# A change to a kernel

A Trainium2 kernel in raw Bass. Each change is traced through the code before it is run; then its result is given, and at the end why.

## The inputs

From the reference program:

~~~python
D_MODEL = 1024
BATCH = 1
SEQ = 512
DEPTH = 1
DEC_BATCH = 8
DEC_SEQ = 1
PAST_LEN = 1024
PAGE_SIZE = 128
LRU_WIDTH = D_MODEL
LRU_BLOCKS = 16
LRU_BLOCK = LRU_WIDTH // LRU_BLOCKS
CONV_W = 4
LRU_C = 8.0
N_HEADS = 16
N_KV = 4
GROUP = N_HEADS // N_KV
HEAD_DIM = 64
WINDOW = 128
NEG_INF = -1e30
N_GROUPS = 4
EXPERTS_PER_GROUP = 8
N_EXPERTS = N_GROUPS * EXPERTS_PER_GROUP
TOP_K = 2
EXPERT_FF = D_MODEL // 2
MOE_BLOCK = 128
ALPHA = (2 * DEPTH) ** 0.25
BETA = (8 * DEPTH) ** -0.25
LN_EPS = 1e-5
SPLITS = (LRU_WIDTH, LRU_WIDTH, N_HEADS * HEAD_DIM, N_KV * HEAD_DIM, N_KV * HEAD_DIM, D_MODEL, D_MODEL)
IN_WIDTH = sum(SPLITS)
kernel_name = "hawk_swa_sink_hiermoe_deepnorm_step"
~~~

The reference program's inputs, by name, type and shape:

~~~text
x_prompt: float32 [1, 512, 1024]
x_sample: float32 [8, 1, 1024]
cache_k: float32 [8, 128, 4, 64]
cache_v: float32 [8, 128, 4, 64]
state_conv: float32 [8, 3, 1024]
state_lru_h: float32 [8, 1024]
w_in: float32 [1024, 5632]
b_in: float32 [5632]
w_conv: float32 [4, 1024]
b_conv: float32 [1024]
w_rg: float32 [16, 64, 64]
b_rg: float32 [16, 64]
w_ig: float32 [16, 64, 64]
b_ig: float32 [16, 64]
lru_lambda: float32 [1024]
sinks: float32 [16]
w_lru_out: float32 [1024, 1024]
w_attn_out: float32 [1024, 1024]
w_o: float32 [1024, 1024]
ln1_g: float32 [1024]
ln1_b: float32 [1024]
w_group: float32 [1024, 4]
b_group: float32 [4]
w_router: float32 [1024, 32]
b_router: float32 [32]
w_gate: float32 [32, 1024, 512]
w_up: float32 [32, 1024, 512]
w_down: float32 [32, 512, 1024]
ln2_g: float32 [1024]
ln2_b: float32 [1024]
~~~

## The kernel

This version passes the check below. Parts that the changes do not touch are left out, as marked.

~~~python
from contextlib import ExitStack
import concourse.bass as bass
from concourse import mybir
F32 = mybir.dt.float32
F32R = mybir.dt.float32r
BF16 = mybir.dt.bfloat16
U32 = mybir.dt.uint32
I32 = mybir.dt.int32
ALU = mybir.AluOpType
ACT = mybir.ActivationFunctionType
AX = mybir.AxisListType
P = 128
D = 1024
KT = D // P
SEQ = 512
NS = 8
T = SEQ + NS
HT = T // 2
TT = 5
ROWS = [P, P, P, P, NS]
CONV = 4
NQ, NKV, GRP, HD, WIN = 16, 4, 4, 64, 128
NB = SEQ // WIN
# ... lines 24 to 33 left out
XPW = 3 + SEQ + NS * CONV
XCW = XPW - 3
XS = SEQ + 3
BODY = 6
# ... lines 38 to 43 stand in the diff
         + [("gl", i) for i in range(4, 8)] + [("lo", i) for i in range(4, 8)]
         + [("ga", i) for i in range(4)] + [("ao", i) for i in range(4)]
         + [("ga", i) for i in range(4, 8)] + [("ao", i) for i in range(4, 8)]
         + [("wo", i) for i in range(8)])
NT = len(TILES)
FIRST = {kind: min(t for t in range(NT) if TILES[t][0] == kind) for kind in dict(TILES)}
W_IN_COL = {"lx": 0, "ly": D, "q": 2 * D, "k": 3 * D, "v": 3 * D + 256, "gl": 3 * D + 512, "ga": 4 * D + 512}
BROW = {"lx": 0, "ly": 8, "q": 16, "k": 24, "v": 26, "gl": 28, "ga": 36}
R_WCONV, R_BCONV, R_BRG, R_BIG, R_LAM, NVEC = 44, 76, 84, 92, 100, 108
LAST = {"lx": "act", "k": "act", "v": "act", "q": "act", "ly": "act", "gl": "act", "ga": "act",
        "lo": "dve", "ao": "dve", "wo": "act"}
AFTER = {}
def _place(t, *steps):
# ... lines 57 to 77 stand in the diff
    STEPS += AFTER.get(_t, [])
def build(nc, A, O):
    ctx = ExitStack()
    with ctx:
        base = 16512
        def at(name, shape, dt, off):
            return nc.alloc_sbuf_tensor_at(name, shape, dt, offset=base + off)
        def sem(name):
            return ctx.enter_context(nc.semaphore(name))
        KB2 = T * 4
        oA, oB, oC, oD = 0, 33280, 67328, 102144
        oE, oF, oG, oH, oI, oJ = 126720, 139136, 147456, 172032, 188416, 204800
# ... lines 90 to 92 left out
        attH = at("attH", [P, 8, T], F32R, oB)
        vT = at("vT", [P, 2, T], F32, oB + 6 * KB2)
        gT = at("gT", [P, 8, XCW], F32, oB + 8 * KB2)
        attL = at("attL", [P, 8, T], F32R, oB + 8 * KB2)
# ... lines 97 to 102 left out
        vec = at("vec", [NVEC, P], F32, oC + 4096 * 5)
        st = at("st", [32, D], F32, oC + 4096 * 6)
        xp = at("xp", [P, 8, XPW], F32, oD)
# ... lines 106 to 111 left out
        vtok = at("vtok", [P, NB, 256], F32, oE + 4 * KB2)
# ... lines 113 to 115 left out
        oc = at("oc", [XPW - SEQ, D], F32, oF)
        qz = at("qz", [P, 16, 32], F32, oF)
# ... lines 118 to 125 stand in the diff
        kwin = at("kwin", [P, 256], F32, oI + 12288)
        snew = at("snew", [NS, 512], F32, oI + 13312)
# ... lines 128 to 135 stand in the diff
        colh = at("colh", [P, 16], F32, oJ + 1984)
        sk8 = at("sk8", [P, NQ], F32, oJ + 2048)
# ... lines 138 to 141 left out
        lam = at("lam", [P, 4, 8], F32, oJ + 2496)
# ... lines 143 to 212 left out
        pair = [ctx.enter_context(nc.psum_tensor(f"ps{n}", [P, 2, 512], F32)) for n in range(4)]
        flat = [p[:, :, :].rearrange("p a b -> p (a b)") for p in pair]
        bank = [pair[n // 2][:, n % 2, :] for n in range(8)]
# ... lines 216 to 219 left out
        s_vec, s_st, s_wg, s_snk, s_snr = sem("vec_loaded"), sem("state_loaded"), sem("gate_w_loaded"), sem("sinks_loaded"), sem("row_sinks_loaded")
# ... lines 221 to 225 left out
        s_vT, s_col = sem("vectors_transposed"), sem("vectors_in_columns")
        s_stT, s_stc = sem("states_transposed"), sem("states_placed")
        s_cf = sem("decay_ready")
        s_lamE = sem("lambda_exp")
        s_lam = sem("lambda_ready")
        s_hi, s_lo = sem("w_hi"), sem("w_lo")
        s_proj = sem("tile_projected")
# ... lines 233 to 235 left out
        s_sig = sem("gates_activated")
# ... lines 237 to 242 left out
        s_ocT, s_ocv, s_ohT, s_ohv = sem("conv_state_T"), sem("conv_state"), sem("h_T"), sem("h_state")
        s_kv_out = sem("kv_stored")
        s_oc_out, s_oh_out = sem("conv_stored"), sem("h_stored")
        s_copy = sem("cache_copied")
        s_ck, s_cv_ld = sem("cache_k_loaded"), sem("cache_v_loaded")
        s_sc, s_ttr, s_nm = sem("scores"), sem("scores_masked"), sem("neg_max")
        s_ex, s_nrm = sem("exps"), sem("probs")
        s_tr, s_pa, s_pd = sem("probs_T"), sem("probs_T_by_act"), sem("probs_T_by_dve")
        s_pv, s_atth, s_attl = sem("attended"), sem("att_hi"), sem("att_lo")
        s_skT, s_ska, s_skd = sem("cache_T"), sem("cache_T_act"), sem("cache_T_dve")
        s_qz, s_ss, s_sm, s_se, s_sn = sem("sample_q"), sem("sample_scores"), sem("sample_max"), sem("sample_exp"), sem("sample_probs")
        s_spT, s_spc, s_spv, s_sah, s_sal = sem("sample_pT"), sem("sample_pT_copied"), sem("sample_pv"), sem("sample_att_hi"), sem("sample_att_lo")
# ... lines 255 to 275 left out
        s_z2, s_sd2, s_y2, s_y3 = sem("ln2_stats"), sem("ln2_root"), sem("ln2_scaled"), sem("y_ready")
        s_yo = [sem(f"y_stored{n}") for n in range(2)]
# ... lines 278 to 284 stand in the diff
        def emptied(t):
# ... lines 286 to 301 stand in the diff
            return ap[:, SEQ + 3:XCW + 3:CONV] if False else ap[:, XS:XCW:CONV]
        NUNIT = len(_UNITS)
        def uses(i, c, r):
# ... lines 305 to 325 stand in the diff
            w_ao = A["w_attn_out"].rearrange("(P a h c) n -> P a c h n", P=2, a=2, h=4)
            w_o = A["w_o"].rearrange("(k p) n -> p k n", p=P)
            def half_chunk(hc):
# ... lines 329 to 340 stand in the diff
                            sp.dma_start(dst[a * HD:(a + 1) * HD, 4 * p2:4 * p2 + 4, :],
                                         w_ao[p2, a, :, :, i * P:i * P + 256]).then_inc(s, 16)
                else:
# ... lines 344 to 353 stand in the diff
                blocks = src.rearrange("(k a) i j -> a i k j", a=2)
                for a in range(2):
                    sp.dma_start(dst[a * HD:(a + 1) * HD, :, a * HD:(a + 1) * HD], blocks[a, :, :, :]).then_inc(s_wg, 16)
            sp.dma_start(sk8[:, :], A["sinks"].rearrange("(a n) -> a n", a=1).to_broadcast([P, NQ])).then_inc(s_snk, 16)
            def chunk(c, e, j):
                n = 3 * j + c
                if c < 2:
                    src = A["w_gate" if c == 0 else "w_up"][bass.ds(e, 1), :, :]
                    src = src.rearrange("e (h p j) f -> p (e h) (j f)", h=2, p=P)
                    dst = slot[n][:, :, :].rearrange("p (h j) f -> p h (j f)", h=2)
                else:
                    src = A["w_down"][bass.ds(e, 1), :, :].rearrange("e (p j) d -> p (e j d)", p=P)
                    dst = slot[n][:, :, :].rearrange("p a b -> p (a b)")
                sp.dma_start(dst, src).then_inc(s_wx[n], 16)
            for hc in range(2, NT // 2):
                half_chunk(hc)
                if hc == 30:
                    sp.wait_ge(s_proj, 56)
                    chunk(0, 0, 0)
                    chunk(1, 0, 0)
                if hc == 32:
                    sp.wait_ge(s_proj, 60)
                    chunk(2, 0, 0)
                    chunk(0, 1, 1)
            sp.wait_ge(s_pv, NUNIT)
            for dst, src in ((lnG, A["ln1_g"]), (lnB, A["ln1_b"])):
                sp.dma_start(dst[:, :], src.rearrange("(a n) -> a n", a=1).to_broadcast([P, D])).then_inc(s_ln, 16)
            sp.wait_ge(s_rec, 8)
            sp.dma_start(wr[:, :, 0:NG], A["w_group"].rearrange("(k p) n -> p k n", p=P)).then_inc(s_ln, 16)
            sp.dma_start(wr[:, :, NG:], A["w_router"].rearrange("(k p) n -> p k n", p=P)).then_inc(s_ln, 16)
            sp.dma_start(rb[:, 0:NG], A["b_group"].rearrange("(a n) -> a n", a=1).to_broadcast([P, NG])).then_inc(s_ln, 16)
# ... lines 385 to 441 left out
            for n in range(TT):
# ... lines 443 to 446 left out
                dst = O["y_prompt"][0, n * P:(n + 1) * P, :] if n < 4 else O["y_sample"][:, 0, :]
# ... lines 448 to 615 left out
        def _(pe):
            mm = nc.tensor.matmul
            def passes(out_of, hi, lo, rhs_h, rhs_l):
                last = None
                for k in range(KT):
                    for n, (w, x) in enumerate(((hi, rhs_h), (hi, rhs_l), (lo, rhs_h))):
                        for a in range(2):
                            last = mm(out_of[:, a, 0:HT], w[:, k, :], x[:, k, a * HT:(a + 1) * HT],
                                      start=(k == 0 and n == 0), stop=(k == KT - 1 and n == 2))
                return last
            pe.wait_ge(s_cst, 3)
            for n in range(TT):
                r = ROWS[n]
                pe.wait_ge(s_x[n], 16)
                if n >= 2:
                    pe.wait_ge(s_xl, n - 1)
# ... lines 632 to 644 stand in the diff
                if t == 0:
                    pe.wait_ge(s_xl, TT)
                if kind == "lo" and i == 0:
                    pe.wait_ge(s_rec, 8)
                if kind == "ao" and i == 0:
                    pe.wait_ge(s_attl, NUNIT)
# ... lines 651 to 653 left out
                    pe.wait_ge(s_mg, 8)
                pe.wait_ge(s_hi, t + 1)
# ... lines 656 to 662 stand in the diff
                    pe.wait_ge(s_stc, 2)
                    pe.wait_ge(s_col, 1)
                else:
                    pe.wait_ge(s_sig, 3 * i - 1)
# ... lines 667 to 672 left out
            def kv():
                pe.wait_ge(s_sig, 3 * 7 + 2)
                pe.wait_ge(*emptied(11))
# ... lines 676 to 683 left out
            def conv_state():
                pe.wait_ge(s_kvd, 2)
                for k in range(KT):
                    last = nc.tensor.transpose(flat[2][0:XPW - SEQ, k * P:(k + 1) * P], xp[:, k, SEQ:XPW], ident[:, :])
# ... lines 688 to 695 stand in the diff
            def scores(u, par):
                p2, n = _UNITS[u]
                if par == 0:
                    if u == 0:
# ... lines 700 to 708 stand in the diff
                for h in range(GRP):
                    last = mm(pair[2][:, h // 2, (h % 2) * 256 + lo:(h % 2) * 256 + 256], qT[:, 4 * p2 + h, n * P:(n + 1) * P],
                              kz[:, p2, par, (n - 1) * P + lo:(n + 1) * P], start=True, stop=True)
                last.then_inc(s_sc, 1)
            def probs_t(u, par):
                p2, n = _UNITS[u]
                pe.wait_ge(s_nrm, 4 * (2 * u + par + 1))
                m = 2 * u + par
                if m == 0:
                    pe.wait_ge(s_kva, 1)
# ... lines 719 to 724 stand in the diff
                for kt in range(2):
                    if n == 0 and kt == 0:
                        continue
                    for h in range(GRP):
                        to = 6 + (kt if n else h // 2)
                        last = nc.tensor.transpose(bank[to][:, h * P:(h + 1) * P], sS[par][:, h, kt * P:(kt + 1) * P], ident[:, :])
# ... lines 731 to 749 stand in the diff
                    pe.wait_ge(s_skd, 1)
                for b in range(4 * r, 4 * r + 4):
                    for p2 in range(2):
                        last = nc.tensor.transpose(bank[6 + p2][:, (b % 4) * P:(b % 4 + 1) * P], cK[:, b, p2 * P:(p2 + 1) * P], ident[:, :])
                last.then_inc(s_skT, 1)
            def sample_scores():
# ... lines 756 to 758 left out
                pe.wait_ge(s_ohv, 2)
                for m in range(16):
                    last = mm(bank[4][32 * (m % 4):32 * (m % 4) + 32, (m // 4) * P:(m // 4 + 1) * P], qz[:, m, :],
                              kS[:, m % 2, m // 2, :], start=True, stop=True)
# ... lines 763 to 771 stand in the diff
                pe.wait_ge(s_cv_ld, 32)
                for m in range(16):
                    last = mm(bank[6][:, m * 8:(m + 1) * 8], cV[:, m // 2, (m % 2) * P:(m % 2 + 1) * P],
                              pTs[:, m // 4, 32 * (m % 4):32 * (m % 4) + 8], start=True, stop=True)
                last.then_inc(s_spv, 1)
            for step in STEPS:
                what, args = step[0], step[1:]
# ... lines 779 to 918 left out
                    pe.wait_ge(s_ov["h"], i + 1)
                    product_down(bank[5], hT[0], slot[2], s_ov["y"])
# ... lines 921 to 926 stand in the diff
                sc.activation(xTh[:, :, n * P:n * P + r], flat[n % 2].rearrange("p (k c) -> p k c", k=KT)[:, :, 0:r],
                              ACT.Copy).then_inc(s_xh, 1)
            act.wait_ge(s_lam, 1)
# ... lines 930 to 938 stand in the diff
                both = ps[:, :, 0:HT]
                if LAST[kind] == "act":
                    act.wait_ge(s_proj, t + 1)
                if kind in BROW:
                    bias = col[:, BROW[kind] + i:BROW[kind] + i + 1]
                if kind == "lx":
# ... lines 945 to 949 left out
                    sc.activation(xp[:, i, 3 + SEQ + 3:XPW:CONV], ps[:, 1, SEQ - HT:HT], ACT.Identity, bias=bias).then_inc(s_eva, 1)
                elif kind == "k":
# ... lines 952 to 956 left out
                    lo = SEQ - P - HT
                    sc.activation(kl[:, i, :], ps[:, 1, lo:HT], ACT.Identity, bias=bias).then_inc(s_eva, 1)
# ... lines 959 to 964 left out
                elif kind == "ly":
# ... lines 966 to 970 left out
                    sc.activation(y2[:, :], y2[:, :], ACT.Tanh, scale=0.7978845608028654).then_inc(s_yt, 1)
                elif kind in ("gl", "ga"):
# ... lines 973 to 975 left out
                    if kind == "gl" and i == 4:
                        act.wait_ge(*emptied(FIRST["lo"] + 3))
                    if kind == "ga" and i == 0:
                        act.wait_ge(*emptied(FIRST["ga"] - 1))
# ... lines 980 to 982 left out
                    sc.activation(halves(sg[:, i % 4, :]), both, ACT.Tanh, bias=b2, scale=0.5).then_inc(s_eva, 1)
                elif kind == "wo":
                    if i == 0:
                        act.wait_ge(s_mg, 8)
                    sc.activation(halves(mixT[:, i, :]), both, ACT.Copy, scale=0.5).then_inc(s_eva, 1)
            def gate(i):
# ... lines 989 to 993 left out
                sc.activation(aL[:, i, :].rearrange("p (a b) -> p a b", a=2), pair[2][:, :, 0:XCW // 2], ACT.Sigmoid,
                              bias=col[:, R_BRG + i:R_BRG + i + 1]).then_inc(s_sig, 1)
                sc.activation(si[i % 2][:, :].rearrange("p (a b) -> p a b", a=2), pair[3][:, :, 0:XCW // 2], ACT.Sigmoid,
# ... lines 997 to 1005 stand in the diff
                    act.wait_ge(s_om, 2 * (i + 1))
                    sc.activation(hL[:, i, :], hL[:, i, :], ACT.Sqrt).then_inc(s_rt, 1)
            def kv():
                act.wait_ge(s_kvT, 1)
                sc.activation(vtok[:, :, :].rearrange("p n c -> p (n c)"), flat[3], ACT.Copy).then_inc(s_kva, 1)
            def exps(u, par):
                p2, n = _UNITS[u]
                lo = 0 if n else P
                m = 2 * u + par
                act.wait_ge(s_nm, 2 * m + 2)
                for h in range(GRP):
                    sc.activation(sS[par][:, h, lo:256], sS[par][:, h, lo:256], ACT.Exp, bias=nm[:, par, h:h + 1],
                                  accum_out=dn[:, par, h:h + 1]).then_inc(s_ex, 1)
                sc.activation(es[:, par, :], es[:, par, :], ACT.Exp).then_inc(s_ex, 1)
            def probs_t(u, par):
                p2, n = _UNITS[u]
# ... lines 1022 to 1027 stand in the diff
                    sc.activation(pT[:, par, 1, 0:256], bank[6][:, 0:256], ACT.Copy).then_inc(s_pa, 1)
# ... lines 1029 to 1035 stand in the diff
                sc.activation(kS[:, 0, 4 * r:4 * r + 4, :], bank[6].rearrange("p (b w) -> p b w", b=4), ACT.Copy).then_inc(s_ska, 1)
            def sample_exps():
                act.wait_ge(s_sm, 7)
# ... lines 1039 to 1041 left out
                sc.activation(smx[:, 2, :], smx[:, 2, :], ACT.Exp).then_inc(s_se, 1)
            def sample_att():
                act.wait_ge(s_spv, 1)
                o = bank[6][:, 0:P].rearrange("p (b P a h) -> p P a h b", b=NS, P=2, a=2)
                for a in range(2):
                    half = slice(a * HD, (a + 1) * HD)
# ... lines 1048 to 1070 stand in the diff
                elif what == "tr":
                    probs_t(*args)
                elif what == "pv":
                    attend(*args)
# ... lines 1075 to 1083 left out
            def x1_t(n):
# ... lines 1085 to 1088 left out
                sc.activation(x1T[n % 2][:, :, 0:r], flat[2].rearrange("p (k c) -> p k c", k=KT)[:, :, 0:r], ACT.Copy).then_inc(s_x1c, 1)
# ... lines 1090 to 1097 left out
            sc.activation(g20[0][:, :, :], g20[0][:, :, :], ACT.Exp).then_inc(s_re, 1)
            act.wait_ge(s_rd, 2)
            sc.activation(w5[3][:, :], w5[3][:, :], ACT.Exp).then_inc(s_re, 1)
# ... lines 1101 to 1133 left out
            with act.If(n_over > 0):
                with act.Fori(0, NOV) as i:
                    act.wait_ge(s_ov["free"], i + 1)
                    act.wait_ge(s_ov["gu"], i + 1)
                    sc.activation(gu[0][:, :], bank[1], ACT.Copy).then_inc(s_ov["ge"], 1)
# ... lines 1139 to 1141 left out
                    sc.activation(ys[0][:, :], bank[5], ACT.Copy, scale=tabW[:, bass.ds(i + NE, 1)]).then_inc(s_ov["ye"], 1)
# ... lines 1143 to 1146 left out
        def _(dve):
            v = nc.vector
            dc = [0]
            def mark(ins):
                dc[0] += 1
                ins.then_inc(d_c, 1)
                return dc[0]
            def link(ins):
                dve.wait_ge(d_c, mark(ins))
            def split_x(n):
                r = ROWS[n]
# ... lines 1158 to 1164 stand in the diff
            dve.wait_ge(s_cst, 4)
            link(v.tensor_scalar(colh[:, :], col[:, 28:44], 0.5, None, ALU.mult))
            la = col[:, R_LAM:R_LAM + 8]
            link(v.tensor_scalar(lam[:, 2, :], la, -1.0, None, ALU.mult))
# ... lines 1169 to 1182 stand in the diff
            link(v.reciprocal(s_, s_))
            link(v.tensor_tensor(s_, s_, z_, ALU.mult))
# ... lines 1185 to 1189 left out
            link(v.tensor_tensor(p_, p_, s_, ALU.mult))
            link(v.tensor_scalar(lam[:, 2, :], lam[:, 2, :], 0.0, None, ALU.max))
            link(v.scalar_tensor_tensor(out=q_, in0=p_, scalar=2.0, in1=lam[:, 2, :], op0=ALU.mult, op1=ALU.add))
            link(v.tensor_scalar(cf[:, :], q_, -8.0, None, ALU.mult))
# ... lines 1194 to 1202 stand in the diff
                    dve.wait_ge(s_stc, 2)
                if i >= 2:
# ... lines 1205 to 1209 left out
                for j in range(1, CONV):
                    r = R_WCONV + 8 * j + i
                    ins = v.scalar_tensor_tensor(out=x[:, :], in0=xp[:, i, j:j + XCW], scalar=col[:, r:r + 1], in1=x[:, :],
                                                 op0=ALU.mult, op1=ALU.add)
                    if j < CONV - 1:
                        link(ins)
                ins.then_inc(s_cv, 1)
            def gated(i):
# ... lines 1218 to 1225 stand in the diff
                    v.tensor_tensor(a2[:, :], aL[:, i, :], aL[:, i, :], ALU.mult).then_inc(s_om, 1)
# ... lines 1227 to 1234 stand in the diff
                    v.tensor_tensor_scan(hL[:, i, 0:SEQ], aL[:, i, 0:SEQ], gT[:, i, 0:SEQ], 0.0, ALU.mult, ALU.add).then_inc(s_h, 1)
                    link(v.tensor_tensor(h0[:, i, :], h0[:, i, :], sample_cols(aL[:, i, :]), ALU.mult))
                    v.tensor_tensor(hL[:, i, SEQ:T], h0[:, i, :], sample_cols(gT[:, i, :]), ALU.add).then_inc(s_h, 1)
            def kv():
# ... lines 1239 to 1241 left out
            def conv_state():
                dve.wait_ge(s_ocT, 1)
                for n in range(2):
                    v.tensor_copy(oc[:, n * 512:(n + 1) * 512], pair[2][0:XPW - SEQ, n, :]).then_inc(s_ocv, 1)
            def h_state():
                dve.wait_ge(s_ohT, 1)
                for n in range(2):
                    v.tensor_copy(oh[:, n * 512:(n + 1) * 512], pair[2][0:NS + 1, n, :]).then_inc(s_ohv, 1)
            def masked(u, par):
                p2, n = _UNITS[u]
                lo = 0 if n else P
                m = 2 * u + par
                dve.wait_ge(s_sc, m + 1)
# ... lines 1255 to 1264 stand in the diff
                for h in range(GRP):
                    head = (2 * p2 + par) * GRP + h
                    v.tensor_tensor_reduce(out=sS[par][:, h, lo:256], in0=pair[2][:, h // 2, (h % 2) * 256 + lo:(h % 2) * 256 + 256],
                                           in1=mask[:, lo:256], scale=HD ** -0.5, scalar=sk8[:, head:head + 1],
                                           op0=ALU.add, op1=ALU.max, accum_out=mx[:, par, h:h + 1]).then_inc(s_ttr, 1)
                dve.wait_ge(s_ttr, 4 * (m + 1))
                v.tensor_scalar(nm[:, par, :], mx[:, par, :], -1.0, None, ALU.mult).then_inc(s_nm, 1)
                g = (2 * p2 + par) * GRP
                v.tensor_tensor(es[:, par, :], sk8[:, g:g + GRP], mx[:, par, :], ALU.subtract).then_inc(s_nm, 1)
            def normal(u, par):
                p2, n = _UNITS[u]
                lo = 0 if n else P
# ... lines 1277 to 1279 left out
                link(v.reciprocal(dn[:, par, :], dn[:, par, :]))
                for h in range(GRP):
                    v.tensor_scalar(sS[par][:, h, lo:256], sS[par][:, h, lo:256], dn[:, par, h:h + 1], None, ALU.mult).then_inc(s_nrm, 1)
# ... lines 1283 to 1290 stand in the diff
                    v.tensor_copy(pT[:, par, 1, 256:512], bank[7][:, 256:512]).then_inc(s_pd, 1)
            def attend(u):
                p2, n = _UNITS[u]
# ... lines 1294 to 1300 stand in the diff
                v.tensor_copy(kS[:, 1, 4 * r:4 * r + 4, :], bank[7].rearrange("p (b w) -> p b w", b=4)).then_inc(s_skd, 1)
                if r == 1:
                    dve.wait_ge(s_ska, 2)
                    dve.wait_ge(s_skd, 2)
                    for p2 in range(2):
                        for a in range(2):
                            half = slice(a * HD, (a + 1) * HD)
                            v.tensor_copy(kS[half, p2, :, 0], kz[half, p2, a, SEQ:T]).then_inc(s_skd, 1)
                    dve.wait_ge(s_qz, 1)
                    dve.wait_ge(*emptied(FIRST["q"] + 7))
                    q4 = qz[:, :, :].rearrange("p (b P) (z a h) -> p P z a h b", P=2, a=2, h=4)
                    for p2 in range(2):
                        for a in range(2):
                            half = slice(a * HD, (a + 1) * HD)
                            v.tensor_copy(q4[half, p2, 0, a, :, :], qT[half, 4 * p2:4 * p2 + 4, SEQ:T]).then_inc(s_qz, 1)
# ... lines 1316 to 1322 stand in the diff
                v.tensor_reduce(smx[:, 0, :], sSm[:, :, :], AX.X, ALU.max).then_inc(s_sm, 1)
                dve.wait_ge(s_sm, 2)
                v.tensor_scalar(smx[:, 0, :], smx[:, 0, :], sks[:, 0:1], None, ALU.max).then_inc(s_sm, 1)
                dve.wait_ge(s_sm, 3)
                v.tensor_scalar(smx[:, 1, :], smx[:, 0, :], -1.0, None, ALU.mult).then_inc(s_sm, 1)
                dve.wait_ge(s_sm, 4)
                v.tensor_scalar(smx[:, 2, :], smx[:, 1, :], sks[:, 0:1], None, ALU.add).then_inc(s_sm, 1)
                link(v.tensor_copy(smx[:, 3, :], smx[:, 0, :]))
                v.tensor_copy(mx[:, 0, :], smx[:, 0, :]).then_inc(s_sm, 1)
                v.tensor_copy(mx[:, 1, :], smx[:, 0, :]).then_inc(s_sm, 1)
            def sample_normal():
                dve.wait_ge(s_se, 5)
                link(v.tensor_tensor(smx[:, 3, :], smx[:, 3, :], smx[:, 2, :], ALU.add))
                link(v.reciprocal(smx[:, 3, :], smx[:, 3, :]))
# ... lines 1337 to 1343 stand in the diff
                for a in range(2):
                    half = slice(a * HD, (a + 1) * HD)
                    for p2 in range(2):
                        ins = v.tensor_tensor(attL[half, 4 * p2:4 * p2 + 4, SEQ:T], o[half, p2, a, :, :],
                                              attH[half, 4 * p2:4 * p2 + 4, SEQ:T].bitcast(F32), ALU.subtract)
                    ins.then_inc(s_sal, 1)
            def read_tile(t):
                kind, i = TILES[t]
                if kind == "ly":
                    dve.wait_ge(*emptied(t))
# ... lines 1354 to 1362 left out
                    v.tensor_tensor(recL[:, i, 0:T], yb[:, :], recH[:, i, 0:T].bitcast(F32), ALU.subtract).then_inc(s_rec, 1)
                elif kind == "lo":
                    dve.wait_ge(s_proj, t + 1)
                    dve.wait_ge(*emptied(FIRST["gl"] + i if i < 4 else FIRST["gl"] + 8 + i - 4))
                    if i == 0:
                        dve.wait_ge(s_spv, 1)
                    v.scalar_tensor_tensor(out=halves(m1[:, i, :]), in0=halves(sg[:, i % 4, :]), scalar=1.0,
                                           in1=pair[t % 2][:, :, 0:HT], op0=ALU.add, op1=ALU.mult).then_inc(s_evd, 1)
                elif kind == "ao":
                    dve.wait_ge(s_proj, t + 1)
                    dve.wait_ge(*emptied(FIRST["ga"] + i if i < 4 else FIRST["ga"] + 8 + i - 4))
                    v.scalar_tensor_tensor(out=halves(sg[:, i % 4, :]), in0=halves(sg[:, i % 4, :]), scalar=1.0,
                                           in1=pair[t % 2][:, :, 0:HT], op0=ALU.add, op1=ALU.mult).then_inc(s_evd, 1)
                    dve.wait_ge(*emptied(t))
# ... lines 1377 to 1404 stand in the diff
                    h_state()
                elif what == "sc":
                    masked(*args)
# ... lines 1408 to 1604 left out
_INS = ["x_prompt", "x_sample", "cache_k", "cache_v", "state_conv", "state_lru_h", "w_in", "b_in", "w_conv", "b_conv",
# ... lines 1606 to 1612 left out
def kernel(**inputs):
# ... lines 1614 to 1618 left out
    ins = {name: nc.dram_tensor("in_" + name, arrays["in_" + name].shape, F32, kind="ExternalInput").ap() for name in _INS}
# ... lines 1620 to 1623 left out
~~~

## The check

Each version is built for the chip and then run in the instruction-level simulator with its race detector on. The run must end, and the outputs must be finite and agree with the reference within bounds. A version can fail by a data race, a semaphore race, a deadlock, NaN or inf, wrong values, a read of memory that it has not written, or a refusal by the build. The simulator fills memory that was never written with NaN and refuses most reads of bytes that still belong to an earlier tile.

## Change 1, to the kernel above

~~~diff
--- before.py
+++ after.py
@@ -38,6 +38,7 @@
 E_LOOP, E_TAIL = 4, 28
 RING = 9
 SLOT = 16384
+AHEAD = 3
 TILES = ([("lx", i) for i in range(8)] + [("k", i) for i in range(2)] + [("v", i) for i in range(2)]
          + [("q", i) for i in range(8)] + [("ly", i) for i in range(8)]
          + [("gl", i) for i in range(4)] + [("lo", i) for i in range(4)]
@@ -57,21 +58,26 @@
     AFTER.setdefault(t, []).extend(steps)
 for _i in range(8):
     _place(_i + 1, ("gate", _i))
-_place(11, ("kv",), ("oc",))
+_place(9, ("exp", 0))
+_place(10, ("exp", 4), ("sq", 0))
+_place(11, ("sq", 4))
+_place(12, ("root",), ("kv",))
+_place(13, ("oc",), ("scan", 0))
+_place(14, ("scan", 4))
 _UNITS = [(p, n) for p in range(2) for n in range(NB)]
-def _unit(u, t):
-    _place(t, ("sc", u, 0))
-    _place(t + 1, ("sc", u, 1), ("nrm", u, 0), ("tr", u, 0))
-    _place(t + 2, ("nrm", u, 1), ("tr", u, 1), ("pv", u))
-_unit(0, 17)
-_place(19, ("oh",))
-_place(20, ("sk", 0), ("sk", 1))
-_place(21, ("ss",))
-_place(22, ("st",), ("sp",))
-for _u in range(1, 8):
-    _unit(_u, 23 + 3 * (_u - 1))
-_place(9, ("lru",))
-_place(14, ("lru_scan",))
+for _u in range(8):
+    _t = 16 if _u == 0 else 21 + 3 * _u
+    _place(_t, ("sc", _u, 0))
+    _place(_t + 1, ("sc", _u, 1), ("nrm", _u, 0))
+    _place(_t + 2, ("nrm", _u, 1), ("tr", _u, 0))
+    _place(_t + 3, ("tr", _u, 1))
+    _place(_t + 4, ("pv", _u))
+_place(20, ("oh",))
+_place(21, ("sk", 0))
+_place(22, ("sk", 1))
+_place(23, ("ss",))
+_place(24, ("st",))
+_place(25, ("sp",))
 STEPS = []
 for _t in range(NT):
     STEPS.append(("tile", _t))
@@ -118,8 +124,8 @@
         oh = at("oh", [NS + 1, D], F32, oF + 4096)
         sg = at("sg", [P, 4, T], F32, oF)
         raw = [at(f"raw{n}", [P, KT, 256], F32, oG + 8192 * n) for n in range(3)]
-        wh = [at(f"wh{n}", [P, KT, P], F32R, oH + 8192 * n) for n in range(2)]
-        wl = [at(f"wl{n}", [P, KT, P], F32R, oH + 8192 * n + 4096) for n in range(2)]
+        rawL = [at(f"rawL{n}", [P, KT, 256], F32R, oG + 8192 * n) for n in range(3)]
+        wh = [at(f"wh{n}", [P, KT, P], F32R, oH + 4096 * n) for n in range(AHEAD + 1)]
         xc = [at(f"xc{n}", [P, XCW], F32, oI + 2176 * n) for n in range(2)]
         si = [at(f"si{n}", [P, XCW], F32, oI + 4352 + 2176 * n) for n in range(2)]
         a2 = at("a2", [P, XCW], F32, oI + 8704)
@@ -128,8 +134,8 @@
         kl = at("kl", [P, 2, P + NS], F32, oI + 10880)
         sS = [at(f"sS{n}", [P, 4, 256], F32, oI + 4096 * n) for n in range(2)]
         pT = at("pT", [P, 2, 2, 512], F32, oI + 8192)
-        sSm = at("sSm", [P, 4, P], F32, oI)
-        pTs = at("pTs", [P, 4, P], F32, oI + 2048)
+        sSm = at("sSm", [P, 4, P], F32, oI + 8192)
+        pTs = at("pTs", [P, 4, P], F32, oI + 10240)
         ident = at("ident", [P, P], F32, oJ)
         mask = at("mask", [P, 256], F32, oJ + 512)
         col = at("col", [P, NVEC], F32, oJ + 1536)
@@ -278,7 +284,7 @@
         d_c, p_c = sem("dve_order"), sem("pool_order")
         block = ctx.enter_context(nc.Block())
         def dmas(hc):
-            return {"q": 2, "ao": 4}.get(TILES[2 * hc][0], 1)
+            return {"q": 4, "ao": 4}.get(TILES[2 * hc][0], 1)
         def raw_full(t):
             hc = t // 2
             return s_raw[hc % 3], 16 * sum(dmas(n) for n in range(hc % 3, hc + 1, 3))
@@ -286,16 +292,10 @@
             who = LAST[TILES[t][0]]
             n = sum(LAST[TILES[m][0]] == who for m in range(t + 1))
             return (s_eva if who == "act" else s_evd), n
-        def wcol(t):
-            kind, i = TILES[t]
-            r = raw[(t // 2) % 3]
-            if kind == "q":
-                return r[:, :, :].rearrange("p k (a m c) -> p k a m c", a=2, m=2)[:, :, :, i % 2, :]
-            return r[:, :, (i % 2) * P:(i % 2 + 1) * P]
-        def wdst(buf, t):
-            if TILES[t][0] == "q":
-                return buf[:, :, :].rearrange("p k (a c) -> p k a c", a=2)
-            return buf[:, :, :]
+        def wcol(t, buf):
+            return buf[(t // 2) % 3][:, :, (t % 2) * P:(t % 2 + 1) * P]
+        def whi(t):
+            return wh[t % (AHEAD + 1)][:, :, :]
         def halves(ap):
             return ap.rearrange("p (a b) -> p a b", a=2)
         def sample_cols(ap):
@@ -305,21 +305,7 @@
             return i * (BODY // r) + c // r + 1
         @block.sync
         def _(sp):
-            b_rows = A["b_in"].rearrange("(r c) -> r c", c=P)
             sp.dma_start(xrow[0][:, :], A["x_prompt"][0, 0:P, :]).then_inc(s_x[0], 16)
-            sp.dma_start(vec[0:16, :], b_rows[0:16, :]).then_inc(s_vec, 16)
-            bq = A["b_in"][2 * D:3 * D].rearrange("(P a h c) -> P a h c", P=2, a=2, h=4)
-            for p2 in range(2):
-                for a in range(2):
-                    sp.dma_start(vec[16 + 4 * p2:20 + 4 * p2, a * HD:(a + 1) * HD], bq[p2, a, :, :]).then_inc(s_vec, 16)
-            sp.dma_start(vec[24:44, :], b_rows[24:44, :]).then_inc(s_vec, 16)
-            sp.dma_start(vec[R_WCONV:R_BCONV, :], A["w_conv"].rearrange("j (k c) -> (j k) c", c=P)).then_inc(s_vec, 16)
-            sp.dma_start(vec[R_BCONV:R_BRG, :], A["b_conv"].rearrange("(k c) -> k c", c=P)).then_inc(s_vec, 16)
-            sp.dma_start(vec[R_BRG:R_BIG, :], A["b_rg"].rearrange("(k a) c -> k (a c)", a=2)).then_inc(s_vec, 16)
-            sp.dma_start(vec[R_BIG:R_LAM, :], A["b_ig"].rearrange("(k a) c -> k (a c)", a=2)).then_inc(s_vec, 16)
-            sp.dma_start(vec[R_LAM:NVEC, :], A["lru_lambda"].rearrange("(k c) -> k c", c=P)).then_inc(s_vec, 16)
-            sp.dma_start(st[0:24, :], A["state_conv"].rearrange("b j d -> (b j) d")).then_inc(s_st, 16)
-            sp.dma_start(st[24:32, :], A["state_lru_h"]).then_inc(s_st, 16)
             w_in = A["w_in"].rearrange("(k p) n -> p k n", p=P)
             w_q = A["w_in"][:, 2 * D:3 * D].rearrange("(k p) (P a m) -> p k P a m", p=P, P=2, a=2)
             w_lo = A["w_lru_out"].rearrange("(k p) n -> p k n", p=P)
@@ -329,12 +315,13 @@
                 kind, i = TILES[2 * hc]
                 dst, s = raw[hc % 3], s_raw[hc % 3]
                 if hc >= 3:
-                    sp.wait_ge(s_hi, 2 * (hc - 3) + 2)
-                    sp.wait_ge(s_lo, 2 * (hc - 3) + 2)
+                    sp.wait_ge(s_proj, 2 * (hc - 3) + 2)
                 if kind == "q":
                     p2, m = i // 4, (i % 4) // 2
                     for a in range(2):
-                        sp.dma_start(dst[:, :, a * P:(a + 1) * P], w_q[:, :, p2, a, m * P:(m + 1) * P]).then_inc(s, 16)
+                        for h in range(2):
+                            sp.dma_start(dst[:, :, h * P + a * HD:h * P + (a + 1) * HD],
+                                         w_q[:, :, p2, a, m * P + h * HD:m * P + (h + 1) * HD]).then_inc(s, 16)
                 elif kind == "ao":
                     for p2 in range(2):
                         for a in range(2):
@@ -344,10 +331,10 @@
                     w = {"lo": w_lo, "wo": w_o}.get(kind, w_in)
                     c = W_IN_COL.get(kind, 0) + i * P
                     sp.dma_start(dst[:, :, :], w[:, :, c:c + 256]).then_inc(s, 16)
-            half_chunk(0)
             for n in range(1, 4):
                 sp.dma_start(xrow[n][:, :], A["x_prompt"][0, n * P:(n + 1) * P, :]).then_inc(s_x[n], 16)
             sp.dma_start(xrow[4][0:NS, :], A["x_sample"][:, 0, :]).then_inc(s_x[4], 16)
+            half_chunk(0)
             half_chunk(1)
             sp.wait_ge(s_cst, 2)
             for dst, src in ((wrg, A["w_rg"]), (wig, A["w_ig"])):
@@ -632,13 +619,12 @@
                 for k in range(KT):
                     last = nc.tensor.transpose(flat[n % 2][:, k * P:k * P + r], xrow[n][0:r, k * P:(k + 1) * P], ident[0:r, 0:r])
                 last.then_inc(s_xT, 1)
-                if n == 0:
-                    pe.wait_ge(s_vec, 16 * 11)
-                    nc.tensor.transpose(bank[4][:, 0:NVEC], vec[:, :], ident[0:NVEC, 0:NVEC]).then_inc(s_vT, 1)
-                    pe.wait_ge(s_st, 32)
-                    for k in range(KT):
-                        last = nc.tensor.transpose(bank[5][:, k * 32:(k + 1) * 32], st[:, k * P:(k + 1) * P], ident[0:32, 0:32])
-                    last.then_inc(s_stT, 1)
+                pe.wait_ge(s_vec, 16 * 11)
+                nc.tensor.transpose(bank[4][:, 0:NVEC], vec[:, :], ident[0:NVEC, 0:NVEC]).then_inc(s_vT, 1)
+                pe.wait_ge(s_st, 32)
+                for k in range(KT):
+                    last = nc.tensor.transpose(bank[5][:, k * 32:(k + 1) * 32], st[:, k * P:(k + 1) * P], ident[0:32, 0:32])
+                last.then_inc(s_stT, 1)
             def tile(t):
                 kind, i = TILES[t]
                 rhs_h, rhs_l = {"lo": (recH, recL), "ao": (attH, attL), "wo": (mgH, mgL)}.get(kind, (xTh, xTl))
@@ -656,7 +642,7 @@
                 pe.wait_ge(s_lo, t + 1)
                 if t >= 2:
                     pe.wait_ge(*emptied(t - 2))
-                passes(pair[t % 2], wh[t % 2], wl[t % 2], rhs_h, rhs_l).then_inc(s_proj, 1)
+                passes(pair[t % 2], wh[t % (AHEAD + 1)], wcol(t, rawL), rhs_h, rhs_l).then_inc(s_proj, 1)
             def gate(i):
                 if i == 0:
                     pe.wait_ge(s_wg, 64)
@@ -688,8 +674,7 @@
                 last.then_inc(s_ocT, 1)
             def h_state():
                 pe.wait_ge(s_h, 16)
-                pe.wait_ge(s_atth, 1)
-                pe.wait_ge(s_attl, 1)
+                pe.wait_ge(s_ttr, 8)
                 for k in range(KT):
                     last = nc.tensor.transpose(flat[2][0:NS + 1, k * P:(k + 1) * P], hL[:, k, SEQ - 1:T], ident[:, :])
                 last.then_inc(s_ohT, 1)
@@ -700,9 +685,9 @@
                         pe.wait_ge(s_ocv, 2)
                     elif u == 1:
                         pe.wait_ge(s_ohv, 2)
+                        pe.wait_ge(s_sm, 1)
                     else:
-                        pe.wait_ge(s_atth, u)
-                        pe.wait_ge(s_attl, u)
+                        pe.wait_ge(s_ttr, 4 * 2 * u)
                 else:
                     pe.wait_ge(s_ttr, 4 * (2 * u + 1))
                 lo = 0 if n else P
@@ -719,6 +704,9 @@
                 elif m == 2:
                     pe.wait_ge(s_sah, 2)
                     pe.wait_ge(s_sal, 2)
+                    pe.wait_ge(s_spc, 1)
+                if u >= 1 and par == 0:
+                    pe.wait_ge(s_attl, u)
                 if m >= 1:
                     pe.wait_ge(s_pa, m)
                     pe.wait_ge(s_pd, m)
@@ -731,19 +719,18 @@
                 last.then_inc(s_tr, 1)
             def attend(u):
                 p2, n = _UNITS[u]
-                pe.wait_ge(s_ttr, 4 * (2 * u + 2))
                 pe.wait_ge(s_pa, 2 * u + 2)
                 pe.wait_ge(s_pd, 2 * u + 2)
                 kts = (1,) if n == 0 else (0, 1)
                 for kt in kts:
                     for par in range(2):
-                        last = mm(bank[4][par * HD:(par + 1) * HD, :], vtok[:, n - 1 + kt, (2 * p2 + par) * HD:(2 * p2 + par + 1) * HD],
+                        last = mm(bank[6][par * HD:(par + 1) * HD, :], vtok[:, n - 1 + kt, (2 * p2 + par) * HD:(2 * p2 + par + 1) * HD],
                                   pT[:, par, kt, :], start=(kt == kts[0]), stop=(kt == 1))
                 last.then_inc(s_pv, 1)
             def cache_t(r):
                 if r == 0:
                     pe.wait_ge(s_ck, 16)
-                    pe.wait_ge(s_pa, 2)
+                    pe.wait_ge(s_attl, 1)
                     pe.wait_ge(s_pd, 2)
                 else:
                     pe.wait_ge(s_ska, 1)
@@ -763,9 +750,8 @@
                 last.then_inc(s_ss, 1)
             def sample_t():
                 pe.wait_ge(s_sn, 4)
-                pe.wait_ge(s_ohv, 2)
                 for m in range(4):
-                    last = nc.tensor.transpose(bank[5][:, m * P:(m + 1) * P], sSm[:, m, :], ident[:, :])
+                    last = nc.tensor.transpose(bank[7][:, m * P:(m + 1) * P], sSm[:, m, :], ident[:, :])
                 last.then_inc(s_spT, 1)
             def sample_pv():
                 pe.wait_ge(s_spc, 1)
@@ -921,6 +907,20 @@
         @block.scalar
         def _(act):
             sc = nc.scalar
+            b_rows = A["b_in"].rearrange("(r c) -> r c", c=P)
+            act.dma_start(vec[0:16, :], b_rows[0:16, :]).then_inc(s_vec, 16)
+            bq = A["b_in"][2 * D:3 * D].rearrange("(P a h c) -> P a h c", P=2, a=2, h=4)
+            for p2 in range(2):
+                for a in range(2):
+                    act.dma_start(vec[16 + 4 * p2:20 + 4 * p2, a * HD:(a + 1) * HD], bq[p2, a, :, :]).then_inc(s_vec, 16)
+            act.dma_start(vec[24:44, :], b_rows[24:44, :]).then_inc(s_vec, 16)
+            act.dma_start(vec[R_WCONV:R_BCONV, :], A["w_conv"].rearrange("j (k c) -> (j k) c", c=P)).then_inc(s_vec, 16)
+            act.dma_start(vec[R_BCONV:R_BRG, :], A["b_conv"].rearrange("(k c) -> k c", c=P)).then_inc(s_vec, 16)
+            act.dma_start(vec[R_BRG:R_BIG, :], A["b_rg"].rearrange("(k a) c -> k (a c)", a=2)).then_inc(s_vec, 16)
+            act.dma_start(vec[R_BIG:R_LAM, :], A["b_ig"].rearrange("(k a) c -> k (a c)", a=2)).then_inc(s_vec, 16)
+            act.dma_start(vec[R_LAM:NVEC, :], A["lru_lambda"].rearrange("(k c) -> k c", c=P)).then_inc(s_vec, 16)
+            act.dma_start(st[0:24, :], A["state_conv"].rearrange("b j d -> (b j) d")).then_inc(s_st, 16)
+            act.dma_start(st[24:32, :], A["state_lru_h"]).then_inc(s_st, 16)
             for n in range(TT):
                 r = ROWS[n]
                 act.wait_ge(s_xT, n + 1)
@@ -930,9 +930,9 @@
             sc.activation(lam[:, 1, :], lam[:, 0, :], ACT.Exp, scale=-1.0).then_inc(s_lamE, 1)
             def w_hi(t):
                 act.wait_ge(*raw_full(t))
-                if t >= 2:
-                    act.wait_ge(s_proj, t - 1)
-                sc.activation(wdst(wh[t % 2], t), wcol(t), ACT.Copy).then_inc(s_hi, 1)
+                if t > AHEAD:
+                    act.wait_ge(s_proj, t - AHEAD)
+                sc.activation(whi(t), wcol(t, raw), ACT.Copy).then_inc(s_hi, 1)
             def read_tile(t):
                 kind, i = TILES[t]
                 ps = pair[t % 2]
@@ -997,9 +997,9 @@
                               bias=col[:, R_BIG + i:R_BIG + i + 1]).then_inc(s_sig, 1)
                 act.wait_ge(s_sig, 3 * i + 1)
                 sc.activation(hL[:, i, :], aL[:, i, :], ACT.Tanh, scale=ncf[:, i:i + 1]).then_inc(s_sig, 1)
-            def decay():
-                act.wait_ge(s_sig, 24)
-                for i in range(8):
+            def decay(first):
+                for i in range(first, first + 4):
+                    act.wait_ge(s_sig, 3 * (i + 1))
                     sc.activation(aL[:, i, :], aL[:, i, :], ACT.Exp, scale=cf[:, i:i + 1]).then_inc(s_a, 1)
             def root():
                 for i in range(8):
@@ -1022,6 +1022,8 @@
                 act.wait_ge(s_tr, 2 * u + par + 1)
                 if u >= 1:
                     act.wait_ge(s_pv, u)
+                if u == 1:
+                    act.wait_ge(s_spv, 1)
                 if n:
                     sc.activation(pT[:, par, 0, :], bank[6], ACT.Copy).then_inc(s_pa, 1)
                 else:
@@ -1029,7 +1031,7 @@
             def attend(u):
                 p2, n = _UNITS[u]
                 act.wait_ge(s_pv, u + 1)
-                sc.activation(attH[:, 4 * p2:4 * p2 + 4, n * P:(n + 1) * P], bank[4].rearrange("p (h q) -> p h q", h=4),
+                sc.activation(attH[:, 4 * p2:4 * p2 + 4, n * P:(n + 1) * P], bank[6].rearrange("p (h q) -> p h q", h=4),
                               ACT.Copy).then_inc(s_atth, 1)
             def cache_t(r):
                 act.wait_ge(s_skT, r + 1)
@@ -1048,23 +1050,23 @@
                     for p2 in range(2):
                         ins = sc.activation(attH[half, 4 * p2:4 * p2 + 4, SEQ:T], o[half, p2, a, :, :], ACT.Copy)
                     ins.then_inc(s_sah, 1)
-            w_hi(0)
+            for t in range(AHEAD):
+                w_hi(t)
             for step in STEPS:
                 what, args = step[0], step[1:]
                 if what == "tile":
                     t = args[0]
-                    if t + 1 < NT:
-                        w_hi(t + 1)
+                    if t + AHEAD < NT:
+                        w_hi(t + AHEAD)
                     if LAST[TILES[t][0]] == "act":
                         read_tile(t)
                 elif what == "gate":
                     gate(*args)
-                elif what == "lru":
-                    decay()
-                elif what == "lru_scan":
-                    pass
+                elif what == "exp":
+                    decay(*args)
+                elif what == "root":
+                    root()
                 elif what == "kv":
-                    root()
                     kv()
                 elif what == "sc":
                     exps(*args)
@@ -1158,7 +1160,8 @@
                 dve.wait_ge(s_xh, n + 1)
                 v.tensor_tensor(xTl[:, :, n * P:n * P + r], flat[n % 2].rearrange("p (k c) -> p k c", k=KT)[:, :, 0:r],
                                 xTh[:, :, n * P:n * P + r].bitcast(F32), ALU.subtract).then_inc(s_xl, 1)
-            split_x(0)
+            for n in range(TT):
+                split_x(n)
             dve.wait_ge(s_vT, 1)
             v.tensor_copy(col[:, :], bank[4][:, 0:NVEC]).then_inc(s_col, 1)
             dve.wait_ge(s_col, 1)
@@ -1169,14 +1172,10 @@
             v.tensor_tensor(lam[:, 0, :], lam[:, 2, :], la, ALU.max).then_inc(s_lam, 1)
             dve.wait_ge(s_stT, 1)
             stp = bank[5][:, 0:256].rearrange("p (k r) -> p k r", k=KT)
-            for b in range(1):
-                for j in range(3):
-                    ins = v.tensor_copy(xp[:, :, 3 + SEQ + j:XPW:CONV], stp[:, :, j:24:3])
+            for j in range(3):
+                ins = v.tensor_copy(xp[:, :, 3 + SEQ + j:XPW:CONV], stp[:, :, j:24:3])
             ins.then_inc(s_stc, 1)
             v.tensor_copy(h0[:, :, :], stp[:, :, 24:32]).then_inc(s_stc, 1)
-            split_x(1)
-            for n in range(2, TT):
-                split_x(n)
             dve.wait_ge(s_lamE, 1)
             z_, s_, q_, p_ = lam[:, 1, :], lam[:, 0, :], lam[:, 3, :], cf[:, :]
             link(v.tensor_scalar(s_, z_, 2.0, None, ALU.add))
@@ -1194,9 +1193,7 @@
             v.tensor_scalar(ncf[:, :], q_, 8.0, None, ALU.mult).then_inc(s_cf, 1)
             def w_lo(t):
                 dve.wait_ge(s_hi, t + 1)
-                if t >= 2:
-                    dve.wait_ge(s_proj, t - 1)
-                v.tensor_tensor(wdst(wl[t % 2], t), wcol(t), wdst(wh[t % 2], t).bitcast(F32), ALU.subtract).then_inc(s_lo, 1)
+                v.tensor_tensor(wcol(t, rawL), wcol(t, raw), whi(t).bitcast(F32), ALU.subtract).then_inc(s_lo, 1)
             def conv(i):
                 dve.wait_ge(*emptied(i))
                 if i == 0:
@@ -1218,8 +1215,8 @@
                 dve.wait_ge(s_cv, i + 1)
                 dve.wait_ge(s_sig, 3 * i + 2)
                 v.tensor_tensor(gT[:, i, :], si[i % 2][:, :], xc[i % 2][:, :], ALU.mult).then_inc(s_gx, 1)
-            def decay():
-                for i in range(8):
+            def square(first):
+                for i in range(first, first + 4):
                     dve.wait_ge(s_a, i + 1)
                     if i:
                         dve.wait_ge(s_om, 2 * i)
@@ -1227,8 +1224,8 @@
                     dve.wait_ge(s_om, 2 * i + 1)
                     v.scalar_tensor_tensor(out=hL[:, i, :], in0=a2[:, :], scalar=1.0, in1=hL[:, i, :],
                                            op0=ALU.add, op1=ALU.mult).then_inc(s_om, 1)
-            def scan():
-                for i in range(8):
+            def scan(first):
+                for i in range(first, first + 4):
                     dve.wait_ge(s_rt, i + 1)
                     dve.wait_ge(s_gx, 8)
                     link(v.tensor_tensor(gT[:, i, :], gT[:, i, :], hL[:, i, :], ALU.mult))
@@ -1255,10 +1252,6 @@
                 if m == 0:
                     dve.wait_ge(s_snk, 16)
                     dve.wait_ge(s_cst, 6)
-                    dve.wait_ge(s_kv_out, 64)
-                    dve.wait_ge(s_cv_ld, 32)
-                if m == 2:
-                    dve.wait_ge(s_spv, 1)
                 if m >= 2:
                     dve.wait_ge(s_tr, m - 1)
                     dve.wait_ge(s_nrm, 4 * (m - 1))
@@ -1283,8 +1276,13 @@
             def probs_t(u, par):
                 p2, n = _UNITS[u]
                 dve.wait_ge(s_tr, 2 * u + par + 1)
-                if u >= 1:
+                if u == 0:
+                    dve.wait_ge(s_kv_out, 64)
+                    dve.wait_ge(s_cv_ld, 32)
+                else:
                     dve.wait_ge(s_pv, u)
+                if u == 1:
+                    dve.wait_ge(s_spv, 1)
                 if n:
                     v.tensor_copy(pT[:, par, 1, :], bank[7]).then_inc(s_pd, 1)
                 else:
@@ -1294,7 +1292,7 @@
                 dve.wait_ge(s_atth, u + 1)
                 if u == 0:
                     dve.wait_ge(s_h, 16)
-                v.tensor_tensor(attL[:, 4 * p2:4 * p2 + 4, n * P:(n + 1) * P], bank[4].rearrange("p (h q) -> p h q", h=4),
+                v.tensor_tensor(attL[:, 4 * p2:4 * p2 + 4, n * P:(n + 1) * P], bank[6].rearrange("p (h q) -> p h q", h=4),
                                 attH[:, 4 * p2:4 * p2 + 4, n * P:(n + 1) * P].bitcast(F32), ALU.subtract).then_inc(s_attl, 1)
             def cache_t(r):
                 dve.wait_ge(s_skT, r + 1)
@@ -1316,7 +1314,7 @@
             def sample_max():
                 dve.wait_ge(s_ss, 1)
                 dve.wait_ge(s_snr, 64)
-                dve.wait_ge(s_tr, 2)
+                dve.wait_ge(s_pv, 1)
                 s4 = bank[4].rearrange("p (m w) -> p m w", m=4)
                 v.tensor_scalar(sSm[:, :, :], s4, HD ** -0.5, None, ALU.mult).then_inc(s_sm, 1)
                 dve.wait_ge(s_sm, 1)
@@ -1337,7 +1335,7 @@
                 for m in range(4):
                     v.tensor_scalar(sSm[:, m, :], sSm[:, m, :], smx[:, 3, m:m + 1], None, ALU.mult).then_inc(s_sn, 1)
                 dve.wait_ge(s_spT, 1)
-                v.tensor_copy(pTs[:, :, :].rearrange("p a b -> p (a b)"), bank[5]).then_inc(s_spc, 1)
+                v.tensor_copy(pTs[:, :, :].rearrange("p a b -> p (a b)"), bank[7]).then_inc(s_spc, 1)
             def sample_att():
                 dve.wait_ge(s_sah, 2)
                 o = bank[6][:, 0:P].rearrange("p (b P a h) -> p P a h b", b=NS, P=2, a=2)
@@ -1377,28 +1375,27 @@
                     link(v.tensor_tensor(sg[:, i % 4, :], sg[:, i % 4, :], m1[:, i, :], ALU.add))
                     link(v.tensor_copy(mgH[:, i, :], sg[:, i % 4, :]))
                     v.tensor_tensor(mgL[:, i, 0:T], sg[:, i % 4, :], mgH[:, i, :].bitcast(F32), ALU.subtract).then_inc(s_mg, 1)
-            w_lo(0)
+            for t in range(AHEAD):
+                w_lo(t)
             for step in STEPS:
                 what, args = step[0], step[1:]
                 if what == "tile":
                     t = args[0]
-                    if t + 1 < NT:
-                        w_lo(t + 1)
+                    if t + AHEAD < NT:
+                        w_lo(t + AHEAD)
                     kind, i = TILES[t]
                     if kind == "lx":
                         conv(i)
                     if kind in ("ly", "lo", "ao"):
                         read_tile(t)
-                    if kind == "lo":
-                        pass
                 elif what == "gate":
                     gated(*args)
-                elif what == "lru":
-                    decay()
+                elif what == "sq":
+                    square(*args)
                 elif what == "kv":
                     kv()
-                elif what == "lru_scan":
-                    scan()
+                elif what == "scan":
+                    scan(*args)
                 elif what == "oc":
                     conv_state()
                 elif what == "oh":
~~~

### Trace

1. Hunks in order.
 - AHEAD = 3 is added. The step placement is remade: `exp`, `sq`, `root` and `scan` are split; units start at 16 and then at 21+3u; oh 20, sk 21/22, ss 23, st 24, sp 25.
 - `rawL` aliases `raw`, `wh` has four 4096 B slots, and `wl` is gone.
 - `sSm`/`pTs` move to oI+8192 and oI+10240.
 - q chunks use 4 DMAs, `wcol` indexes by t%2, and the refill waits on s_proj.
 - The vec/st loads move to the Activation queue, and half_chunk(0) goes after the x rows.
 - PE: vec/st transposes follow the x loop, attend uses bank 6, and sample_t uses bank 7. Waits change in h_state, scores, probs_t, attend, cache_t and sample_t.
 - ACT: w_hi runs three ahead, with decay(first), root, and new s_spv waits.
 - DVE: w_lo works in place, square/scan are split, and the s_kv_out/s_cv_ld waits move to probs_t.

2. Column layout. Kind starts are lx 0, k 8, v 10, q 12, ly 20, gl 28, lo 32, gl 36, lo 40, ga 44, ao 48, ga 52, ao 56, wo 60; NT = 68. All are even, so t%2 equals i%2. For q, `h * P + a * HD` takes source `m * P + h * HD`, so tile h holds a=0 then a=1, as the old (a, m, c) view gave. Four transfers match `"q": 4`.

3. Can a high part be overwritten while in use? Slots are t%4, ending at oH+16384 = oI. w_hi(4) waits s_proj 1, so tile 0 is done; w_hi(30) waits 27, covering tile 26; w_hi(67) waits 64, covering tile 63. Closed by `act.wait_ge(s_proj, t - AHEAD)`.

4. In-place low part. w_hi(t) reads raw; `dve.wait_ge(s_hi, t + 1)` holds w_lo(t), which reads and writes the same elements at the same addresses. PE waits s_lo t+1. Refill hc=3 waits s_proj 2 (tiles 0, 1), hc=10 waits 16, hc=33 waits 62. The rawL output is F32R and the matmul reads F32R written under that name. Both old consumers precede the matmul, so s_proj replaces s_hi and s_lo.

5. Does lookahead deadlock? At step t ACT runs w_hi(t+3), needing s_proj t, i.e. tile t-1, which needs emptied(t-3), already issued. Its chunk needs at most s_proj t-1. At the end, SP waits 60 before half chunk 33, while w_hi(66) at step 63 needs s_proj 63 anyway. No cycle.

6. Prologue. ACT issues its loads, then copies x. PE transposes five x tiles (s_xl n-1 from n=2), then vec and st; DVE splits five, then waits s_vT. ACT waits s_lam after its copies. Every wait points backward. The three initial w_hi need half chunks 0 and 1, both issued before SP waits on s_cst.

7. Recurrence. exp(i) waits s_sig 3(i+1), after Tanh read aL[i]; square waits s_a i+1; root waits s_om 2(i+1); scan waits s_rt i+1. Steps 9, 10, 11, 12, 13, 14 respect this. `a2` reuse keeps its s_om wait.

8. Step 20 holds tile 20, pv 0, oh; step 24 holds sc(1,0) before st; step 25 sc(1,1), nrm(1,0), then sp. Steps 27/28 are tr(1,1), sc(2,0) / pv 1, sc(2,1), nrm(2,0).

9. Banks. Scores use 4/5. h_state waits s_ttr 8, so both score sets are read. scores(1,0) waits s_ohv 2 and s_sm 1, the read of sample scores in bank 4. Later units wait s_ttr 8u. attend(u) in bank 6 follows s_pa and s_pd 2u+2; probs_t(u+1,0) waits s_attl u+1; cache_t waits s_attl 1. sample_t in bank 7 waits s_sn 4, after DVE waited s_skd and s_ska 2. No open bank conflict.

10. oI region. sSm = 8192..10240 is pT[0,0]; pTs = 10240..12288 is pT[0,1]. sample_max waits s_pv 1; probs_t(1,·) waits s_spv 1 on both engines, after PE read sSm and pTs. Could ACT write pT[1,1,0:256] (14336..15360) over `snew` (13312..15360) before its store? Of ACT and DVE, DVE alone waits s_kv_out. But ACT waits s_tr 2, and PE before that transpose waits s_pd 1, raised after DVE waited `s_kv_out, 64` and `s_cv_ld, 32`. Ordered. ACT's earlier write, 10240..11264, misses kwin and snew.

11. sS reuse: masked m=4 at step 27 waits s_tr 3 (step 26) and s_nrm 12; m=5 waits s_tr 4 (step 27). The last unit, steps 42 to 46, has the same spacing. mx is written by sample_max, then by masked(1,0) with no s_spv wait now. If ACT runs sample_exps at ss, w_lo(27) waits s_hi 28, which ACT raises after s_sm 7. That dispatch line is left out.

12. Cycle at step 24? PE scores(1,0) needs only s_ohv 2 and s_sm 1; masked(1,0) follows; sample_normal raises s_sn; sample_t then raises s_spT for DVE. sc(1,1) needs s_ttr 12. No cycle.

13. Moves past tiles. oc now follows tiles 12 and 13, and oh follows tile 20, so the PE order s_proj once gave is lost. The allocations of qT, recL and hL and the ly/q waits are left out. If those lines wait on s_ocT or s_ohT, PE reaches both transposes without needing the blocked engine, so neither would deadlock. No printed line shows an overlap.

14. Forecast: the printed lines support a pass. The riskiest new access is ACT's pT write over snew, closed by `pe.wait_ge(s_pd, m)` behind the DVE wait on s_kv_out. The residual risk is a race at tile 20 between the rec writes and the late hL transpose.

Verdict before the run: it passes the check (chance of passing: 66 in 100).

### Result

The version failed with a data race.

~~~text
PsumBankConflict: PSUM bank conflict (core 0): DVE READ(ps2) and the earlier PE WRITE(ps2) both use PSUM bank 4, partitions 0-31, and nothing orders them: the earlier instruction is PE instruction #77 and engine DVE is only synchronized with PE instructions through #76.
Prior Instruction I-1148 :  PE Matmult wait:S[vec_loaded]>=176 out=[dt.float32@ps2_set:[[1024, 128], [1, 108]]] in=[dt.float32@ident_106_set:[[128, 108], [1, 108]], dt.float32@vec_66_set:[[128, 108], [1, 128]]] start_tensor_calc=True stop_tensor_calc=True is_transpose=True tile_size=(128, 128) tile_position=(0, 0)  update:S[vectors_transposed]++1
Current Instruction I-6882 : DVE TensorCopy wait:S[vectors_transposed]>=1 out=[dt.float32@col_108_set:[[108, 128], [1, 108]]] in=[dt.float32@ps2_set:[[1024, 128], [1, 108]]]  update:S[vectors_in_columns]++1
~~~

## Why change 1 failed

Another version passed the same check. Against the failing version (the hunks that bear on the fault; 5 others are left out):

~~~diff
--- before.py
+++ after.py
@@ -619,12 +619,12 @@
                 for k in range(KT):
                     last = nc.tensor.transpose(flat[n % 2][:, k * P:k * P + r], xrow[n][0:r, k * P:(k + 1) * P], ident[0:r, 0:r])
                 last.then_inc(s_xT, 1)
-                pe.wait_ge(s_vec, 16 * 11)
-                nc.tensor.transpose(bank[4][:, 0:NVEC], vec[:, :], ident[0:NVEC, 0:NVEC]).then_inc(s_vT, 1)
-                pe.wait_ge(s_st, 32)
-                for k in range(KT):
-                    last = nc.tensor.transpose(bank[5][:, k * 32:(k + 1) * 32], st[:, k * P:(k + 1) * P], ident[0:32, 0:32])
-                last.then_inc(s_stT, 1)
+            pe.wait_ge(s_vec, 16 * 11)
+            nc.tensor.transpose(bank[4][:, 0:NVEC], vec[:, :], ident[0:NVEC, 0:NVEC]).then_inc(s_vT, 1)
+            pe.wait_ge(s_st, 32)
+            for k in range(KT):
+                last = nc.tensor.transpose(bank[5][:, k * 32:(k + 1) * 32], st[:, k * P:(k + 1) * P], ident[0:32, 0:32])
+            last.then_inc(s_stT, 1)
             def tile(t):
                 kind, i = TILES[t]
                 rhs_h, rhs_l = {"lo": (recH, recL), "ao": (attH, attL), "wo": (mgH, mgL)}.get(kind, (xTh, xTl))
@@ -681,6 +681,8 @@
             def scores(u, par):
                 p2, n = _UNITS[u]
                 if par == 0:
+                    if n == 0:
+                        pe.wait_ge(*emptied(FIRST["q"] + 4 * p2 + 3))
                     if u == 0:
                         pe.wait_ge(s_ocv, 2)
                     elif u == 1:
~~~

The old block stood under `if n == 0:`. The change deletes that line, but the block keeps the indentation of the body of `for n in range(TT):`, so PE makes the `vec` and `st` transposes in all five trips and raises `s_vT` five times. DVE waits only `dve.wait_ge(s_vT, 1)` before `v.tensor_copy(col[:, :], bank[4][:, 0:NVEC])`; the first trip meets it.

Each trip has 8 + 1 + 8 = 17 PE transposes. Four trips give 68 and the fifth's x transposes end at 76, so #77 is the fifth `vec` transpose. DVE is ordered through #76 by `split_x(4)`: `s_xT` 5, then `s_xh` 5. Nothing orders #77 with the read of bank 4.

The repair's first hunk moves the block out of the loop. One transpose then makes the one increment, which cures the fault. The passing kernel was protected by `if n == 0:`.

The deciding rule, in the message and in the Trainium skill's PSUM page, is that two engines on one bank and quadrant need an order. That page says an overlap raises `PSUM_COLLISION` and mostly gives the reader wrong data. The rewritten values are the same, and ACT and DVE work precedes the read, so whether the two would overlap on a chip is not run.

The trace in hindsight. Step 6 went wrong, after step 1's "vec/st transposes follow the x loop". It assumed that the lost `if` took its body out of the loop and never checked indentation. The added `pe.wait_ge(s_vec, 16 * 11)` stands level with `last.then_inc(s_xT, 1)`, while `def tile(t):` is one level out. Counting the increments of `s_vT`, five against a wait for 1, would have shown the race.

Step 9's "No open bank conflict" was false for the same reason: it left out the prologue's repeated writes to bank 4 (`vec`) and bank 5 (`st`).

Step 9 also missed a likely second fault (not run). Unit 0 moves from step 17 to 16. Tile 16 waits `emptied(t - 2)`, which is 14, yet `scores(0, 0)` reads `qT[:, 4 * p2 + h, ...]` up to h = 3, written by ACT from tile 15. The waits printed in `scores` do not cover that. At step 17 tile 17's wait on 15 did. The passing version adds `pe.wait_ge(*emptied(FIRST["q"] + 4 * p2 + 3))`. Step 13 looked at late moves and not at this early one.

To carry over. When a change removes a guard inside a loop, read the indentation of what remains and count the increments per semaphore against the consumer's wait. When a step moves one tile earlier, recheck which evacuation its `emptied(t - 2)` ordering still covers.
